# A change to a kernel

A Trainium2 kernel in Tile. Each change is traced through the code before it is run; then its result is given, and at the end why.

## The inputs

From the reference program:

~~~python
D_MODEL = 1024
BATCH = 1
SEQ = 256
DEPTH = 1
HEAD_DIM = 64
Q_BLOCK = 128
A_HEADS = 4
IDX_HEADS = 4
IDX_DIM = 32
DSA_TOPK = 256
B_HEADS = 4
N_NSA_KV = 6
CMP_BLOCK = 32
CMP_STRIDE = 16
CMP_HIDDEN = 256
SLC_BLOCK = 64
SLC_TOPN = 16
WINDOW = 512
FORCE_SCORE = 1e9
C_HEADS = 4
C_VDIM = 2 * HEAD_DIM
N_BUCKETS = 32
MAX_DISTANCE = 128
N_BIAS_HEADS = A_HEADS + B_HEADS + C_HEADS
N_EXPERTS = 32
TOP_K = 4
D_FF = D_MODEL
SWIGLU_LIMIT = 7.0
SWIGLU_ALPHA = 1.702
DN_ALPHA = (2 * DEPTH) ** 0.25
DN_BETA = (8 * DEPTH) ** -0.25
LN_EPS = 1e-5
A_W = A_HEADS * HEAD_DIM
B_W = B_HEADS * HEAD_DIM
C_W = C_HEADS * C_VDIM
IN_SIZES = (A_HEADS * HEAD_DIM, HEAD_DIM, HEAD_DIM,
            IDX_HEADS * IDX_DIM, IDX_DIM, IDX_HEADS,
            B_HEADS * HEAD_DIM, N_NSA_KV * HEAD_DIM, 3 * B_HEADS,
            C_HEADS * 2 * HEAD_DIM, C_HEADS * 2 * HEAD_DIM, C_W,
            3 * D_MODEL)
D_IN = sum(IN_SIZES)
kernel_name = "hybrid_dsa_nsa_diff_moe_deepnorm_adaln"
def setup_inputs(seed: int = 0) -> dict:
    key = jax.random.key(seed)
    ks = jax.random.split(key, 32)
    L, D = DEPTH, D_MODEL
    cmp_in = CMP_BLOCK * HEAD_DIM
    return {
        "x": _normal(ks[0], (BATCH, SEQ, D), 1.0),
        "c": _normal(ks[1], (BATCH, D), 1.0),
        "rel_bias": _normal(ks[2], (N_BUCKETS, N_BIAS_HEADS), 0.5),
        "mod_attn_w": _normal(ks[3], (L, D, 3 * D), 0.1 * D ** -0.5),
        "mod_attn_b": _normal(ks[4], (L, 3 * D), 0.02),
        "w_in": _normal(ks[5], (L, D, D_IN), D ** -0.5),
        "cmp_pos": _normal(ks[6], (L, 2, CMP_BLOCK, HEAD_DIM), 0.1),
        "cmp_w1": _normal(ks[7], (L, 2, cmp_in, CMP_HIDDEN), cmp_in ** -0.5),
        "cmp_w2": _normal(ks[8], (L, 2, CMP_HIDDEN, HEAD_DIM), CMP_HIDDEN ** -0.5),
        "diff_lambda": _normal(ks[9], (L, 4, HEAD_DIM), 0.1),
        "diff_norm_g": 1.0 + _normal(ks[10], (L, C_VDIM), 0.02),
        "w_branch_a": _normal(ks[11], (L, A_W, D), A_W ** -0.5),
        "w_branch_b": _normal(ks[12], (L, B_W, D), B_W ** -0.5),
        "w_branch_c": _normal(ks[13], (L, C_W, D), C_W ** -0.5),
        "w_out": _normal(ks[14], (L, D, D), DN_BETA * D ** -0.5),
        "ln1_g": 1.0 + _normal(ks[15], (L, D), 0.02),
        "ln1_b": _normal(ks[16], (L, D), 0.02),
        "mod_ffn_w": _normal(ks[17], (L, D, 3 * D), 0.1 * D ** -0.5),
        "mod_ffn_b": _normal(ks[18], (L, 3 * D), 0.02),
        "router_w": _normal(ks[19], (L, D, N_EXPERTS), D ** -0.5),
        "router_b": _normal(ks[20], (L, N_EXPERTS), 0.01),
        "exp_w_gu": _normal(ks[21], (L, N_EXPERTS, D, 2 * D_FF), D ** -0.5),
        "exp_b_gu": _normal(ks[22], (L, N_EXPERTS, 2 * D_FF), 0.02),
        "exp_w_down": _normal(ks[23], (L, N_EXPERTS, D_FF, D), DN_BETA * D_FF ** -0.5),
        "exp_b_down": _normal(ks[24], (L, N_EXPERTS, D), 0.02),
        "ln2_g": 1.0 + _normal(ks[25], (L, D), 0.02),
        "ln2_b": _normal(ks[26], (L, D), 0.02),
    }
def setup_inputs(seed=0):
    import zlib
    import numpy as np
    out = dict(_drawn_inputs(seed))
    spreads = {}
    factors = {'cmp_pos': 3.288,
     'diff_lambda': 5.356,
     'diff_norm_g': 6.158,
     'router_b': 4.155,
     'exp_b_gu': 8.0,
     'exp_b_down': 6.38,
     'ln2_g': 2.801,
     'ln2_b': 2.803}
    for name, (base, spread) in spreads.items():
        noise = np.random.default_rng([zlib.crc32(name.encode()), seed]).standard_normal(out[name].shape)
        drawn = base * np.exp(spread * noise) if base else spread * noise
        out[name] = __import__('jax').numpy.asarray(drawn.astype(out[name].dtype))
    for name, factor in factors.items():
        out[name] = (out[name] * factor).astype(out[name].dtype)
    return out
~~~

## The kernel

This version passes the check below. Parts that the changes do not touch are left out, as marked.

~~~python
import math
from contextlib import ExitStack
import numpy as np
import concourse.bass as bass
import concourse.tile as tile
from concourse import mybir
F32 = mybir.dt.float32
F32R = mybir.dt.float32r
I32 = mybir.dt.int32
AF = mybir.ActivationFunctionType
OP = mybir.AluOpType
AX = mybir.AxisListType
S = 256
D = 1024
NE = 32
LAM_INIT = 0.2
ALPHA = 2.0 ** 0.25
EPS = 1e-5
NEG = -1e30
TAKEN = -3e38
# ... lines 21 to 31 stand in the diff
    j = np.arange(128)[None, :]
    parts = [
        ("ident", (p == j)),
        ("upper", (p < j)),
        ("ones", np.ones((128, 128))),
        ("fold16", (p % 16 == np.arange(16)[None, :])),
        ("iota", np.where(j < CAP, j - BIG, 0.0) + 0 * p),
        ("iota64", np.arange(64)[None, :] - BIG + 0 * p),
        ("diag", np.where(j <= p, 0.0, NEG)),
# ... lines 41 to 47 stand in the diff
        ("side", (p // 64 == np.arange(2)[None, :])),
    ]
    first = ("upper", "fold16", "diag", "cmp0", "cmp1", "swap")
    groups = []
    for early in (False, True):
        at, arrays = 0, []
        for name, a in parts:
            if (name in first) == early:
# ... lines 56 to 61 left out
def _buckets():
# ... lines 63 to 65 left out
    nf = np.maximum(n, 1).astype(np.float32)
    large = 16 + (np.log(nf / np.float32(16)) / np.float32(math.log(8.0)) * np.float32(16)).astype(np.int32)
    b = np.where(n < 16, n, np.minimum(large, 31))
    one = np.zeros((33, 384), np.float32)
    one[b[d >= 0], v[d >= 0]] = 1.0
    one[32, d < 0] = NEG
    return one
class Stream:
# ... lines 74 to 105 stand in the diff
        self.todo.append((key, get, n, whole))
    def high(self, last):
        while self.highs <= min(last, 2 * len(self.todo) - 1):
            half = self.highs
            u, s = divmod(half, 2)
            key, get, n, whole = self.todo[u]
            if s == 0:
                self.cur = get()
            m = n // 2
            src = self.raw(self.cur[s] if isinstance(self.cur, tuple) else self.cur[:, s * m:(s + 1) * m])[:, :m]
            self.parts[half] = [src, None, None, m]
            self.highs += 1
            if s in whole:
                continue
            hi = self.parts[half][1] = self.rounded()
            self.nc.scalar.activation(hi[:, :m], src, AF.Copy)
    def low(self, last):
        while self.lows <= min(last, self.highs - 1):
            part = self.parts[self.lows]
            src, hi, _, m = part
            self.lows += 1
            if hi is None:
                continue
            part[2] = self.low_slot()
            self.nc.vector.tensor_sub(part[2][:, :m], src, hi[:, :m].bitcast(F32))
# ... lines 131 to 134 left out
    def use(self, key, s):
# ... lines 136 to 138 left out
        src, hi, lo, m = self.parts.pop(h)
# ... lines 140 to 142 left out
def body(tc, A, taps=None):
    nc = tc.nc
    ctx = ExitStack()
    V, ACT, PE, POOL = nc.vector, nc.scalar, nc.tensor, nc.gpsimd
    with ctx:
        wp = ctx.enter_context(tc.tile_pool(name="w", bufs=1))
        cp = ctx.enter_context(tc.tile_pool(name="const", bufs=1))
        psp = ctx.enter_context(tc.tile_pool(name="ps", bufs=8, space=bass.MemoryType.PSUM))
        dp = ctx.enter_context(tc.tile_pool(name="dram", bufs=1, space=bass.MemoryType.DRAM))
        ctx.enter_context(tc.manual_schedule(engines={mybir.EngineType.PE, mybir.EngineType.SP, mybir.EngineType.Pool}))
        W = Stream(nc, wp, 3)
        def ps():
            return psp.tile([128, 512], F32, tag="b", name="b")
        def mm(out, x, w, start, stop, **kw):
            PE.matmul(out, x, w, start=start, stop=stop, skip_group_check=True, **kw)
        def mm3(out, w, xh, xl, start, stop):
            mm(out, w[0], xh, start, False)
            mm(out, w[1], xh, False, False)
            mm(out, w[0], xl, False, stop)
        def mm3b(out, xh, xl, w, start, stop):
# ... lines 163 to 168 stand in the diff
            return (cst1 if early else cst)[:rows, at:at + n]
        eps = cp.tile([128, 1], F32, name="eps")
        V.memset(eps, EPS)
        scol = cp.tile([128, 8], F32, name="scol")
        pp = cp.tile([128, 2, 64], F32, name="pp")
        cnt = cp.tile([128, 32], F32, name="cnt")
        def s8(shape, name, dt=F32):
            return cp.tile(shape, dt, tag="s8", name=name, bufs=6)
        g2d = dp.tile([1, D], F32, name="g2d")
        modd = dp.tile([2, D], F32, name="modd")
        p1 = ExitStack()
        with p1:
            q = p1.enter_context(tc.tile_pool(name="p1", bufs=1))
            def s4(name, shape=(128, D)):
                return q.tile(list(shape), F32, tag="s4", name=name, bufs=9)
# ... lines 184 to 232 left out
            def g1_prepare(k):
# ... lines 234 to 239 left out
                junk = s4("junk")
                for s in (1, 0):
                    V.tensor_tensor_reduce(out=junk, in0=r[s], in1=srow, scale=0.5,
                                           scalar=mb[:, s * 8 + k:s * 8 + k + 1], op0=OP.mult, op1=OP.add,
                                           accum_out=mod[:, s * 8 + k:s * 8 + k + 1])
# ... lines 245 to 255 left out
                )):
                    hi = W.rounded()
                    lo = W.low_slot()
# ... lines 259 to 544 left out
                def half(n):
                    r = W.raw(A["modg"][r0 + n // 2][:, (n % 2) * D:(n % 2 + 1) * D])
                    V.scalar_tensor_tensor(state["a"], r, scol[:, n:n + 1],
                                           state["a"], op0=OP.mult, op1=OP.add)
# ... lines 549 to 554 left out
            def row(i, queue=POOL):
                t = s4("row")
                queue.dma_start(out=t, in_=A["rows"][i].partition_broadcast(128))
                return t
# ... lines 559 to 572 left out
                V.tensor_scalar(R["g2"][:, c], b, 1.0, None, op0=OP.add)
# ... lines 574 to 672 left out
            bias = {1: bias_tile(1), 0: bias_tile(0)}
# ... lines 674 to 706 left out
            def step_of(step):
# ... lines 708 to 726 left out
                def out():
                    nonlocal pending
                    if pending is not None:
                        gate_out(pending)
                        pending = None
# ... lines 732 to 741 left out
                def rows():
# ... lines 743 to 750 left out
                rows()
                product()
                finish()
# ... lines 754 to 761 stand in the diff
                    yb[dq] = [ps(), ps(), ps()]
                w = W.use(("br", dq), s)
                for g, (k0, k1) in enumerate(((0, 2), (2, 4), (4, 8))):
# ... lines 765 to 778 left out
            with tc.manual_schedule(engines={mybir.EngineType.DVE, mybir.EngineType.Activation}):
# ... lines 780 to 793 left out
                for i in range(2):
# ... lines 795 to 797 left out
                    b3 = b.rearrange("p (h t) -> p h t", h=4)
# ... lines 799 to 836 left out
                output(dq - 1)
                merge(dq)
            rest(len(rowtasks))
# ... lines 840 to 862 stand in the diff
            xnT = s8([128, 8, S], "xnT")
            h2 = s8([128, 2, D], "h2")
            x1 = s8([128, 2, D], "x1")
            lgT = s1("lgT", (32, S))
            lgb = ps()
            lg = lgb[:, 0:64].rearrange("p (i e) -> p i e", i=2)
            st, mv, rs = ([sm(f"{n}{i}", (128, w)) for i in range(2)] for n, w in (("st", 2), ("mv", 2), ("rs", 2)))
            halves = (slice(0, 512), slice(512, 1024))
# ... lines 871 to 895 stand in the diff
            def logits(i):
                for k in range(8):
                    mm(lgp[:32, i * 128:(i + 1) * 128], rwg[:, k], xnT[:, k, i * 128:(i + 1) * 128], False, k == 7)
                c = slice(i * 128, (i + 1) * 128)
                ACT.activation(lgT[:, c], lgp[:32, c], AF.Identity, bias=rb)
            def turn_logits(i):
                PE.transpose(lg[:, i], lgT[:, i * 128:(i + 1) * 128], C("ident", 32)[:, 0:32])
            ACT.activation(x1[:, 0, 0:2], eps.to_broadcast([128, 2]), AF.Sqrt)
# ... lines 904 to 910 stand in the diff
            spread(1)
            V.tensor_tensor(rwg, rw, cols[:, 0, :, None].to_broadcast([128, 8, 32]), OP.mult)
            V.tensor_add(rb, rb, lgp[:32, 256:257])
            turn_norm(0)
            norm(1)
# ... lines 916 to 930 stand in the diff
            left = sm("left", (128, 2))
            ex = sm("ex", (128, 2, 32))
# ... lines 933 to 935 left out
            fourth = v8[:, :, 3:4].to_broadcast([128, 2, 32])
            V.tensor_tensor(ex, lg, v8[:, :, 0:1].to_broadcast([128, 2, 32]), OP.subtract)
# ... lines 938 to 951 left out
            mm(b[:, 64:96], C("ones"), mask[:, 0], True, False)
            mm(b[:, 64:96], C("ones"), mask[:, 1], False, True)
            warm(4)
            V.tensor_mul(ex, ex, mask)
            V.tensor_reduce(es, ex, axis=AX.X, op=OP.add)
            V.reciprocal(es, es)
            V.tensor_tensor(pp[:, :, 32:64], ex, es[:, :, None].to_broadcast([128, 2, 32]), OP.mult)
            V.scalar_tensor_tensor(pp[:, :, 0:32], b[:, 0:64].rearrange("p (i e) -> p i e", i=2), -BIG, mask,
# ... lines 960 to 970 stand in the diff
                    engine.tensor_scalar(sel[:, i], C("iota"), src[:, i, p:p + 1], -float(past), op0=OP.subtract,
# ... lines 972 to 980 stand in the diff
        def at(table, t, f):
            table.setdefault(t, []).append(f)
        def run(table, t):
            for f in table.pop(t, []):
                f()
        class Group:
            def __init__(self, src, members, past=0):
# ... lines 988 to 1000 stand in the diff
                for s, (p, wide) in enumerate(self.members):
                    sel = self.sel[:, :, 128 * s:128 * s + 128]
# ... lines 1003 to 1016 stand in the diff
                        sel = self.sel[:, i, 0:width]
                        if nn == 2:
                            sel = self.sel[:, i].rearrange("p (s j) -> p s j", s=2)[:, :, 0:64]
                        mm(b[:, c * width:(c + 1) * width], tok[:, i, (2 * c2 + c) * 128:(2 * c2 + c + 1) * 128],
                           sel, i == 0, i == 1)
# ... lines 1022 to 1035 stand in the diff
            def slots(self, t):
                n = len(self.members)
                b = ps()
                for s in range(n):
                    for i in range(2):
                        PE.transpose(b[:, s * 256 + i * 128:s * 256 + i * 128 + 128],
                                     self.sel[:, i, s * 128:s * 128 + 128].bitcast(F32), C("ident"))
                at(side, t + 2, lambda: ACT.activation(
                    self.selT[:, 0:n], b[:, 0:n * 256].rearrange("p (s t) -> p s t", s=n), AF.Copy))
            def weights(self, t):
                n = len(self.members)
                b = ps()
                for s, (p, wide) in enumerate(self.members):
                    for i in range(2):
                        mm(b[:, 2 * s:2 * s + 2], self.sel[:, i, s * 128:s * 128 + 128], self.w(i, p), i == 0, i == 1)
                at(side, t + 2, lambda: V.tensor_reduce(self.wsl[:, 0:n], b[:, 0:2 * n].rearrange("p (s r) -> p s r", s=n),
# ... lines 1052 to 1057 stand in the diff
                        run(side, 0)
                self.slots(-2)
                self.weights(-2)
# ... lines 1061 to 1066 stand in the diff
                at(turn, rest + 2, lambda: self.weights(rest + 2))
        acc = []
        class Expert:
            def __init__(self, G, slot, key, pick, t0):
                self.G, self.slot, self.key, self.pick, self.t0 = G, slot, key, pick, t0
                self.gm, self.th, self.act, self.y = {}, {}, {}, {}
            def gate(self, f, v, width, t):
# ... lines 1074 to 1080 left out
            def weigh(self, y):
                wsl = self.G.wsl[:, self.slot:self.slot + 1]
                yh, yl = t2k("yh", 2, F32R), t2k("yl", 1, F32R)
                return (yh, yl, lambda: ACT.activation(yh, y, AF.Copy, scale=wsl),
                        lambda: V.scalar_tensor_tensor(yl, y, wsl, yh.bitcast(F32), op0=OP.mult, op1=OP.subtract))
            def begin_acc(self):
                if not acc:
                    acc.extend([[ps(), ps()], [ps(), ps()]])
        class Wide(Expert):
# ... lines 1090 to 1096 stand in the diff
                        self.b = ps()
# ... lines 1098 to 1107 stand in the diff
                        self.part(f, up, b)
                else:
                    kh, n = divmod(u - 8, 2)
# ... lines 1111 to 1124 stand in the diff
                t = self.t0 + 8 * f + 4 * up + 4
                if not up:
                    return self.gate(f, b, 512, t + 1)
                def finish():
                    gm, up = self.gm[f], self.th[f]
                    V.tensor_scalar(up, b, 7.0, -7.0, op0=OP.min, op1=OP.max)
                    V.scalar_tensor_tensor(gm, up, 1.0, gm, op0=OP.add, op1=OP.mult)
                at(side, t, finish)
                def turned():
# ... lines 1134 to 1142 stand in the diff
                yh, yl, high, low = self.weigh(self.y[n])
# ... lines 1144 to 1154 stand in the diff
                v, odd = divmod(h, 2)
# ... lines 1156 to 1162 stand in the diff
                        self.b = ps()
# ... lines 1164 to 1170 stand in the diff
                        self.part(f, b)
                else:
                    r = v - 8
                    if r == 0:
                        self.y = ps()
                    for k2 in range(2):
                        c = 2 * (r % 2) + k2
# ... lines 1178 to 1182 left out
            def part(self, f, b):
# ... lines 1184 to 1186 left out
                def turned():
# ... lines 1188 to 1200 left out
                    at(side, t + 2, begin)
                    at(side, t + 2, lambda: V.scalar_tensor_tensor(a[:, 0:256], th[:, 0:256], 1.0, gm[:, 0:256],
                                                                   op0=OP.add, op1=OP.mult))
                at(turn, t + 1, turned)
            def leave(self):
                t = self.t0 + 24
                yh, yl, high, low = self.weigh(self.y)
# ... lines 1208 to 1244 stand in the diff
        kcol = mp.tile([128, 2], F32, name="kcol")
# ... lines 1246 to 1262 stand in the diff
        at(turn, 2, lambda: G0.slots(2))
        at(turn, 3, lambda: G0.weights(3))
        def sort_1():
            kj = pq[:, 0]
            V.scalar_tensor_tensor(key, cnt, 32.0, C("key"), op0=OP.mult, op1=OP.add)
            V.scalar_tensor_tensor(kj, key, 1.0, C("id32"), op0=OP.mult, op1=OP.mult, accum_out=kcol[:, 0:1])
# ... lines 1269 to 1279 stand in the diff
            mm(b[0:1, 32:64], kcol[0:32, 0:1], perm[0:32], True, True)
            z = ps()
            for i in range(2):
# ... lines 1283 to 1290 stand in the diff
            for s in range(2):
                b = ps()
                rows = slice(32 * s, 32 * s + 32)
                for i in range(2):
                    mm(b[:, i * 32:i * 32 + 32], ppT[rows, i * 128:(i + 1) * 128], perm[rows], True, True,
                       tile_position=(32 * s, 0))
                def out(s=s, b=b):
                    b = b[:, 0:64].rearrange("p (i e) -> p i e", i=2)
                    if s:
                        half_weights(pqw, b)
                    else:
                        V.tensor_copy(pq, b)
# ... lines 1303 to 1306 left out
        def sort_4():
            bdn = acc_bias[0]
            for i in range(2):
                for n in range(2):
                    mm(acc[i][n], ppT[32:64, i * 128:(i + 1) * 128], bdn[32:64, n * 512:(n + 1) * 512], False, False,
                       tile_position=(32, 0))
        acc_bias = []
        at(first, 35, load_4)
        at(side, 0, sort_1)
        at(turn, 0, sort_2)
        at(turn, 2, sort_3)
# ... lines 1318 to 1382 stand in the diff
            ACT.activation(junk[i], rr[i], AF.Square, bias=mv[i][:, 0:1], accum_out=mv[i][:, 1:2])
            ACT.activation(rs[i][:, 0:1], mv[i][:, 1:2], AF.Sqrt, bias=eps[:], scale=1.0 / D)
        def finish(i, n, queue):
            r = rr[i][:, halves[n]]
            V.scalar_tensor_tensor(r, r, mv[i][:, 0:1], lng[:, halves[n]], op0=OP.add, op1=OP.mult)
            V.scalar_tensor_tensor(r, r, rs[i][:, 0:1], lnb[:, halves[n]], op0=OP.mult, op1=OP.add)
            queue.dma_start(out=A["out"][i][:, halves[n]], in_=r)
# ... lines 1390 to 1397 left out
        ACT.activation(r, r, AF.Identity, bias=rs[0][:, 1:2], scale=rs[0][:, 0:1])
# ... lines 1399 to 1428 left out
    at = np.cumsum([0, 256, 64, 64, 128, 32, 4, 256, 384, 12, 512, 512, 512, 3072])
# ... lines 1430 to 1472 left out
~~~

## The check

Each version is built for the chip and then run in the instruction-level simulator with its race detector on. The run must end, and the outputs must be finite and agree with the reference within bounds. A version can fail by a data race, a semaphore race, a deadlock, NaN or inf, wrong values, a read of memory that it has not written, or a refusal by the build. The simulator fills memory that was never written with NaN and refuses most reads of bytes that still belong to an earlier tile. Tile gives a tile its slot at its first write; tiles of one tag take their slots in the order in which the code first writes them, while other ready work may be reordered; a deadlock over slots is found when the kernel is built.

## Change 1, to the kernel above

~~~diff
--- before.py
+++ after.py
@@ -21,11 +21,13 @@
 BIG = 1000.0
 CAP = 128
 HALF = 64
-WIDE = 9
+FIXED = 2
+WIDE = 8
 RAW_BUFS = 10
 LOW_BUFS = 4
-RAW_MORE = 9
-AHEAD = 3
+RAW_MORE = 11
+PAIRS = 3
+AHEAD = 4
 CONSTS = {}
 def _constants():
     p = np.arange(128)[:, None]
@@ -41,7 +43,7 @@
         ("cmp0", np.where(16 * np.arange(32)[None, :] + 31 <= p, 0.0, NEG)),
         ("cmp1", np.where((16 * np.arange(32)[None, :] + 31 <= p + 128) & (np.arange(32)[None, :] < 15), 0.0, NEG)),
         ("iota32", np.arange(32)[None, :] + 0 * p),
-        ("key", 31 - np.arange(32)[None, :] + np.where(np.arange(32)[None, :] == 0, 1e6, 0) + 0 * p),
+        ("key", 31 - np.arange(32)[None, :] + np.maximum(FIXED - np.arange(32)[None, :], 0) * 1e6 + 0 * p),
         ("swap", (j == (p + 64) % 128)),
         ("id32", (p % 32 == np.arange(32)[None, :])),
         ("row", p),
@@ -74,32 +76,31 @@
     def __init__(self, nc, pool, ahead):
         self.nc, self.pool, self.ahead = nc, pool, ahead
         self.todo, self.highs, self.lows, self.parts, self.at = [], 0, 0, {}, {}
-        self.extra, self.splits, self.subs, self.count = None, 0, 0, 0
+        self.extra, self.big, self.count, self.turn = None, None, 0, True
     def raw(self, ap):
         r = self.slot()
         self.nc.sync.dma_start(out=r[:, :ap.shape[-1]], in_=ap)
         return r
-    def slot(self):
+    def slot(self, lasting=False):
         if self.extra is None:
             return self.pool.tile([128, 1024], F32, tag="raw", name="raw", bufs=RAW_BUFS)
-        n = self.count % (RAW_BUFS + RAW_MORE)
+        total = RAW_BUFS + 4 + LOW_BUFS + RAW_MORE + 2 * PAIRS if self.turn else RAW_BUFS
+        n = self.count % total
+        if lasting and n >= total - 2 * PAIRS:
+            self.count += total - n
+            n = 0
         self.count += 1
-        if n < RAW_BUFS:
-            return self.pool.tile([128, 1024], F32, tag="raw", name="raw", bufs=RAW_BUFS)
-        if n == RAW_BUFS + RAW_MORE - 1:
-            return self.extra.tile([128, 1024], F32, tag="raw3", name="raw", bufs=1)
-        return self.extra.tile([128, 1024], F32, tag="raw2", name="raw", bufs=RAW_MORE - 1)
+        for pool, tag, bufs in ((self.pool, "raw", RAW_BUFS), (self.pool, "hi", 4), (self.pool, "lo", LOW_BUFS),
+                                (self.extra, "raw2", RAW_MORE)):
+            if n < bufs:
+                return pool.tile([128, 1024], F32, tag=tag, name="raw", bufs=bufs)
+            n -= bufs
+        if n % 2 == 0:
+            self.pair = self.big([128, 2, 1024], "raw")
+        return self.pair[:, n % 2]
     def low_slot(self):
-        if self.extra is not None:
-            self.subs += 1
-            if self.subs % (LOW_BUFS + 1) < 1:
-                return self.extra.tile([128, 1024], F32R, tag="lo2", name="lo", bufs=1)
         return self.pool.tile([128, 1024], F32R, tag="lo", name="lo", bufs=LOW_BUFS)
     def rounded(self):
-        if self.extra is not None:
-            self.splits += 1
-            if self.splits % 5 < 1:
-                return self.extra.tile([128, 1024], F32R, tag="hi2", name="hi", bufs=1)
         return self.pool.tile([128, 1024], F32R, tag="hi", name="hi", bufs=4)
     def add(self, key, get, n=2048, whole=()):
         self.at[key] = len(self.todo)
@@ -163,6 +164,17 @@
             mm(out, xh, w[0], start, False)
             mm(out, xh, w[1], False, False)
             mm(out, xl, w[0], False, stop)
+        def add_units(key, half, wide):
+            def get(u):
+                if wide:
+                    return half(u, 0), half(u, 1)
+                if u < 8:
+                    f, r = divmod(u, 4)
+                    return tuple(half(4 * f + 2 * up + r // 2, r % 2) for up in range(2))
+                r = u - 8
+                return tuple(half(8 + 2 * (r // 2) + n, r % 2) for n in range(2))
+            for u in range(12):
+                W.add((key, u), lambda u=u: get(u), whole=(0, 1))
         cst = cp.tile([128, A["cst"].shape[1]], F32, name="cst")
         def C(name, rows=128):
             early, at, n = CONSTS[name]
@@ -754,8 +766,8 @@
             with tc.manual_schedule(engines={mybir.EngineType.DVE, mybir.EngineType.Activation}):
                 for step in range(n_maps + 4):
                     step_of(step)
-            for u in range(12):
-                W.add((0, u), lambda u=u: A["wexp"][0, u])
+            for p in range(FIXED):
+                add_units(p, lambda u, s, p=p: A["wexp"][p, u][:, s * D:(s + 1) * D], False)
             yb, mt = {}, {}
             def branch_half(dq, s):
                 if s == 0:
@@ -840,23 +852,15 @@
             lgp = ps()
             cols = sm("cols", (128, 2, 8))
             rwg = s1("rwg", (128, 8, 32))
-            bgr = s8([128, D], "bgr")
-            bgu = s8([128, D], "bgu", F32R)
-            for s in range(4):
-                nc.sync.dma_start(out=bgr[32 * s:32 * s + 32, :], in_=A["bgu"][s // 2])
-            ACT.activation(bgu, bgr, AF.Copy)
-            for s in (1, 3):
-                r = slice(32 * s, 32 * s + 32)
-                V.tensor_sub(bgu[r], bgr[r], bgu[r].bitcast(F32))
-            R["ln1g"], R["ln1b"] = row(4, nc.sync), row(5, nc.sync)
-            xr = [s4("xr") for _ in range(2)]
+            xr = s8([128, 2, D], "xr")
             for i in range(2):
-                nc.sync.dma_start(out=xr[i], in_=A["x"][i])
+                nc.sync.dma_start(out=xr[:, i], in_=A["x"][i])
             for n, t in enumerate((R["G2"], R["B2"])):
                 POOL.dma_start(out=modd[n:n + 1], in_=t[0:1])
             POOL.dma_start(out=cols, in_=modd.rearrange("n (k p) -> p n k", p=128))
             W.ahead = 1
             output(3)
+            W.high(2 * W.at[0, 0] + RAW_BUFS - 1)
             for k in range(8):
                 mm(lgp[:32, 256:257], rw[:, k], cols[:, 1, k:k + 1], k == 0, k == 7)
             ctx.enter_context(tc.manual_schedule(engines={mybir.EngineType.DVE, mybir.EngineType.Activation}))
@@ -871,25 +875,25 @@
             def add(i, n):
                 r, c = x1[:, i], halves[n]
                 V.tensor_mul(r[:, c], yo[i][n], R["g1h"][:, c])
-                V.scalar_tensor_tensor(r[:, c], xr[i][:, c], ALPHA, r[:, c], op0=OP.mult, op1=OP.add,
+                V.scalar_tensor_tensor(r[:, c], xr[:, i, c], ALPHA, r[:, c], op0=OP.mult, op1=OP.add,
                                        accum_out=st[i][:, n:n + 1])
             def spread(i):
                 V.tensor_scalar(mv[i][:, 0:1], st[i][:, 0:1], st[i][:, 1:2], -1.0 / D, op0=OP.add, op1=OP.mult)
-                ACT.activation(xr[i], x1[:, i], AF.Square, bias=mv[i][:, 0:1], accum_out=mv[i][:, 1:2])
+                ACT.activation(xr[:, i], x1[:, i], AF.Square, bias=mv[i][:, 0:1], accum_out=mv[i][:, 1:2])
                 ACT.activation(rs[i][:, 0:1], mv[i][:, 1:2], AF.Sqrt, bias=eps[:], scale=1.0 / D)
             def norm(i):
                 V.reciprocal(rs[i][:, 0:1], rs[i][:, 0:1])
                 V.tensor_mul(rs[i][:, 1:2], mv[i][:, 0:1], rs[i][:, 0:1])
                 for c in halves:
-                    ACT.activation(xr[i][:, c], x1[:, i, c], AF.Identity, bias=rs[i][:, 1:2], scale=rs[i][:, 0:1])
+                    ACT.activation(xr[:, i, c], x1[:, i, c], AF.Identity, bias=rs[i][:, 1:2], scale=rs[i][:, 0:1])
             def modulate(i):
-                V.tensor_mul(h2[:, i], xr[i], R["G2"])
+                V.tensor_mul(h2[:, i], xr[:, i], R["G2"])
                 V.tensor_add(h2[:, i], h2[:, i], R["B2"])
             def turn_norm(i):
                 for g in range(2):
                     b = ps()
                     for c in range(4):
-                        PE.transpose(b[:, c * 128:(c + 1) * 128], xr[i][:, (4 * g + c) * 128:(4 * g + c + 1) * 128],
+                        PE.transpose(b[:, c * 128:(c + 1) * 128], xr[:, i, (4 * g + c) * 128:(4 * g + c + 1) * 128],
                                      C("ident"))
                     ACT.activation(xnT[:, 4 * g:4 * g + 4, i * 128:(i + 1) * 128],
                                    b.rearrange("p (c t) -> p c t", c=4), AF.Copy)
@@ -904,7 +908,6 @@
             add(0, 0)
             add(0, 1)
             spread(0)
-            W.high(2 * W.at[0, 0] + 1)
             add(1, 0)
             norm(0)
             add(1, 1)
@@ -916,15 +919,10 @@
             modulate(0)
             logits(0)
             turn_norm(1)
-            W.high(2 * W.at[0, 0] + 2)
             turn_logits(0)
             logits(1)
             turn_logits(1)
             modulate(1)
-            W.low(2 * W.at[0, 0] + 1)
-            for i in range(2):
-                POOL.tensor_tensor(x1[:, i], xr[i], R["ln1g"], OP.mult)
-                POOL.tensor_tensor(x1[:, i], x1[:, i], R["ln1b"], OP.add)
             warm(8)
             v8 = sm("v8", (128, 2, 8))
             gt4, eq4, pre, mask = (sm(n, (128, 2, 32)) for n in ("gt4", "eq4", "pre", "mask"))
@@ -960,11 +958,13 @@
                                    op0=OP.add, op1=OP.mult)
             V.tensor_copy(cnt, b[:, 64:96])
         mp = ctx.enter_context(tc.tile_pool(name="moe", bufs=1, reuse_waits="tile"))
-        W.extra, W.subs, W.splits, W.count = mp, 2, 3, 3
+        W.extra, W.big, W.count = mp, s8, RAW_BUFS
         def t2k(name, bufs, dt=F32):
             return mp.tile([128, 512], dt, tag=name, name=name, bufs=bufs)
-        for name, bufs in (("ah", 2), ("al", 2), ("yh", 2)):
-            t2k(name, bufs)
+        bgr = W.slot()
+        bgu = mp.tile([128, D], F32R, name="bgu")
+        for s in range(4):
+            nc.sync.dma_start(out=bgr[32 * s:32 * s + 32, :], in_=A["bgu"][s // 2])
         def choose(sel, src, p, past, engine=POOL):
             for i in range(2):
                 if past:
@@ -972,9 +972,9 @@
                                          op1=OP.is_equal)
                 else:
                     engine.tensor_scalar(sel[:, i], C("iota"), src[:, i, p:p + 1], None, op0=OP.is_equal)
-        def choose_64(sel, src, p):
+        def choose_64(sel, src, p, engine=POOL):
             for i in range(2):
-                POOL.tensor_scalar(sel[:, i].rearrange("p (r j) -> p r j", r=2),
+                engine.tensor_scalar(sel[:, i].rearrange("p (r j) -> p r j", r=2),
                                    C("iota64")[:, None, :].to_broadcast([128, 2, 64]), src[:, i, p:p + 1], None,
                                    op0=OP.is_equal)
         first, side, last, turn = {}, {}, {}, {}
@@ -988,13 +988,13 @@
                 self.src, self.members, self.past = src, members, past
                 self.wide = [s for s, (p, wide) in enumerate(members) if wide]
                 self.narrow = [s for s, (p, wide) in enumerate(members) if not wide]
-                self.X, self.pickN = None, {}
+                self.pickN = {}
+                self.width = 128 * len(self.wide) + 64 * len(self.narrow)
+            def x(self, s):
+                a = 128 * s if s in self.wide else 128 * len(self.wide) + 64 * self.narrow.index(s)
+                return self.X[:, :, a:a + (128 if s in self.wide else 64)]
             def choose(self, engine=POOL):
-                if self.wide and self.X is None:
-                    X = s8([128, 2, 8, 128], "X", F32R)
-                    self.X = [X[:, 0], X[:, 1]]
-                if self.narrow:
-                    self.XN = mp.tile([128, 8, 2, HALF], F32, tag="XN", name="XN", bufs=2)
+                self.X = mp.tile([128, 8, 192], F32, tag="X", name="X", bufs=2)
                 self.sel = mp.tile([128, 2, 256], F32R, tag="sel", name="sel", bufs=1)
                 self.selT = mp.tile([128, 2, 256], F32R, tag="selT", name="selT", bufs=1)
                 self.wsl = mp.tile([128, 2], F32, tag="wsl", name="wsl", bufs=2)
@@ -1003,14 +1003,17 @@
                     if wide:
                         choose(sel, self.src, p, self.past, engine)
                     else:
-                        self.pickN[s] = mp.tile([128, 128], F32R, tag="pickN", name="pickN", bufs=4)
-                        POOL.tensor_copy(self.pickN[s].rearrange("p (e s) -> p e s", e=2),
-                                         pick[:, :, p:p + 1].to_broadcast([128, 2, 64]))
-                        choose_64(sel, self.src, p)
+                        choose_64(sel, self.src, p, engine)
+            def biases(self):
+                for s in self.narrow:
+                    p = self.members[s][0]
+                    self.pickN[s] = mp.tile([128, 128], F32R, tag="pickN", name="pickN", bufs=4)
+                    POOL.tensor_copy(self.pickN[s].rearrange("p (e s) -> p e s", e=2),
+                                     pick[:, :, p:p + 1].to_broadcast([128, 2, 64]))
             def gather(self, t, c2, s):
                 tok = (tokh, tokl)[s]
                 nw, nn = len(self.wide), len(self.narrow)
-                width = 128 * nw + 64 * nn
+                width = self.width
                 b = ps()
                 for c in range(2):
                     for i in range(2):
@@ -1022,14 +1025,11 @@
                 bv = b[:, 0:2 * width].rearrange("p (c w) -> p c w", c=2)
                 k = slice(2 * c2, 2 * c2 + 2)
                 def out():
-                    if nw:
-                        ACT.activation(self.X[s][:, k], bv[:, :, 0:128], AF.Copy)
-                    if nn:
-                        x = self.XN[:, k, 0:nn].rearrange("p c m j -> p c (m j)")
-                        if s == 0:
-                            V.tensor_copy(x, bv[:, :, 128 * nw:])
-                        else:
-                            V.tensor_add(x, bv[:, :, 128 * nw:], x)
+                    x = self.X[:, k, 0:width]
+                    if s == 0:
+                        ACT.activation(x, bv, AF.Copy)
+                    else:
+                        V.tensor_add(x, bv, x)
                 at(side, t + 2, out)
             def w(self, i, p):
                 return (pqw if self.src is pq else ppw)[:, i, p]
@@ -1052,6 +1052,7 @@
                                                         axis=AX.X, op=OP.add))
             def now(self):
                 self.choose()
+                self.biases()
                 for c2 in range(4):
                     for s in range(2):
                         self.gather(-2, c2, s)
@@ -1061,6 +1062,7 @@
                 run(side, 0)
             def plan(self, t, gathers, rest):
                 at(side, t, self.choose)
+                at(side, t, self.biases)
                 for n, x in enumerate(gathers):
                     at(turn, x, lambda x=x, n=n: self.gather(x, n // 2, n % 2))
                 at(turn, rest, lambda: self.slots(rest))
@@ -1090,7 +1092,6 @@
             def step(self, h):
                 u, s = divmod(h, 2)
                 w = W.use((self.key, u), s)
-                X = self.G.X
                 if u < 8:
                     c, kh = divmod(u, 2)
                     if kh == 0 and s == 0:
@@ -1098,10 +1099,7 @@
                     b = self.b
                     for k2 in range(2):
                         k = 4 * kh + 2 * s + k2
-                        hi, lo = w(k2 * 512, 512)
-                        mm(b, X[0][:, k], hi, k == 0, False)
-                        mm(b, X[0][:, k], lo, False, False)
-                        mm(b, X[1][:, k], hi, False, False)
+                        mm(b, self.G.x(self.slot)[:, k], w(k2 * 512, 512), k == 0, False)
                     if kh == 1 and s == 1:
                         f, up = divmod(c, 2)
                         mm(b, self.pick[:, up].to_broadcast([128, 128]), bgu[:, f * 512:(f + 1) * 512], False, True)
@@ -1111,14 +1109,9 @@
                     if kh == 0 and s == 0:
                         self.y[n] = ps()
                     y = self.y[n]
-                    ah, al = self.act[kh]
                     for k2 in range(2):
                         a = slice((2 * s + k2) * 128, (2 * s + k2 + 1) * 128)
-                        st, end = (kh, s, k2) == (0, 0, 0), (kh, s, k2) == (1, 1, 1)
-                        hi, lo = w(k2 * 512, 512)
-                        mm(y, ah[:, a], hi, st, False)
-                        mm(y, ah[:, a], lo, False, False)
-                        mm(y, al[:, a], hi, False, end)
+                        mm(y, self.act[kh][:, a], w(k2 * 512, 512), (kh, s, k2) == (0, 0, 0), (kh, s, k2) == (1, 1, 1))
                     if kh == 1 and s == 1:
                         self.leave(n)
             def part(self, f, up, b):
@@ -1134,9 +1127,8 @@
                     z = ps()
                     for j in range(4):
                         PE.transpose(z[:, j * 128:(j + 1) * 128], self.gm[f][:, j * 128:(j + 1) * 128], C("ident"))
-                    ah, al = self.act[f] = t2k("ah", 2, F32R), t2k("al", 2, F32R)
-                    at(first, t + 2, lambda: ACT.activation(ah, z, AF.Copy))
-                    at(last, t + 2, lambda: V.tensor_sub(al, z, ah.bitcast(F32)))
+                    a = self.act[f] = t2k("an", 2)
+                    at(first, t + 2, lambda: ACT.activation(a, z, AF.Copy))
                 at(turn, t + f, turned)
             def leave(self, n):
                 t = self.t0 + 22 + 2 * n
@@ -1144,11 +1136,9 @@
                 at(side, t, high)
                 at(side, t + 1, low)
                 def scatter():
-                    self.begin_acc()
                     for i in range(2):
                         for yy in (yh, yl):
-                            mm(acc[i][n], self.G.selT[:, self.slot, i * 128:(i + 1) * 128], yy,
-                               self.t0 == 0 and self.key == 0 and yy is yh, False)
+                            mm(acc[i][n], self.G.selT[:, self.slot, i * 128:(i + 1) * 128], yy, False, False)
                 at(turn, t + 1, scatter)
         class Narrow(Expert):
             def step(self, h):
@@ -1156,7 +1146,7 @@
                 if not odd:
                     return
                 w = [W.use((self.key, v), s) for s in range(2)]
-                XN = self.G.XN[:, :, self.G.narrow.index(self.slot)]
+                X = self.G.x(self.slot)
                 if v < 8:
                     f, r = divmod(v, 4)
                     if r == 0:
@@ -1164,7 +1154,7 @@
                     b = self.b
                     for k2 in range(2):
                         for e in range(2):
-                            mm(b[64 * e:64 * e + 64], XN[:, 2 * r + k2], w[e](k2 * 512, 512), r + k2 == 0, False,
+                            mm(b[64 * e:64 * e + 64], X[:, 2 * r + k2], w[e](k2 * 512, 512), r + k2 == 0, False,
                                tile_position=(0, 64 * e))
                     if r == 3:
                         mm(b, self.G.pickN[self.slot], bgu[:, f * 512:(f + 1) * 512], False, True)
@@ -1208,37 +1198,37 @@
                 at(side, t, high)
                 at(side, t + 1, low)
                 def scatter():
+                    self.begin_acc()
                     for i in range(2):
                         for yy in (yh, yl):
                             for n in range(2):
                                 rows = slice(64 * n, 64 * n + 64)
                                 mm(acc[i][n], self.G.selT[rows, self.slot, i * 128:(i + 1) * 128],
-                                   yy[rows], False, False, tile_position=(64 * n, 0))
+                                   yy[rows], self.t0 == 0 and yy is yh, False, tile_position=(64 * n, 0))
                 at(turn, t + 1, scatter)
         def sweep(experts, total, base):
             for t in range(total + 2):
                 run(first, t)
-                W.high(base + t + AHEAD + 1)
+                W.high(base + t + AHEAD)
                 run(side, t)
-                W.low(base + t + AHEAD)
                 run(last, t)
                 if t < total:
                     experts[t // 24].step(t % 24)
                 run(turn, t)
-        G0 = Group(pp, [(0, True)])
+        G0 = Group(pp, [(1, False), (0, False)])
         G0.choose(V)
-        W.high(2 * W.at[0, 0] + 4)
-        W.low(2 * W.at[0, 0] + 4)
+        W.high(2 * W.at[0, 0] + AHEAD)
+        ACT.activation(bgu, bgr, AF.Copy)
+        for s in (1, 3):
+            r = slice(32 * s, 32 * s + 32)
+            V.tensor_sub(bgu[r], bgr[r], bgu[r].bitcast(F32))
         for g in range(2):
             b = ps()
             for c in range(4):
                 for i in range(2):
                     mm(b[:, c * 128:(c + 1) * 128], h2[:, i, (4 * g + c) * 128:(4 * g + c + 1) * 128],
-                       G0.sel[:, i, 0:128].bitcast(F32), i == 0, i == 1)
-            b3 = b.rearrange("p (c w) -> p c w", c=4)
-            k = slice(4 * g, 4 * g + 4)
-            ACT.activation(G0.X[0][:, k], b3, AF.Copy)
-            V.tensor_sub(G0.X[1][:, k], b3, G0.X[0][:, k].bitcast(F32))
+                       G0.sel[:, i].bitcast(F32).rearrange("p (s j) -> p s j", s=2)[:, :, 0:64], i == 0, i == 1)
+            ACT.activation(G0.X[:, 4 * g:4 * g + 4, 0:128], b.rearrange("p (c w) -> p c w", c=4), AF.Copy)
         tokh = s8([128, 2, D], "tokh", F32R)
         tokl = s8([128, 2, D], "tokl", F32R)
         key = mp.tile([128, 32], F32, name="key")
@@ -1246,17 +1236,14 @@
         perm = mp.tile([128, 32], F32, name="perm")
         pick = mp.tile([128, 2, 32], F32R, name="pick")
         pqw = mp.tile([128, 2, 32, 2], F32R, name="pqw")
-        ppw = mp.tile([128, 2, 1, 2], F32R, name="ppw")
+        ppw = mp.tile([128, 2, FIXED, 2], F32R, name="ppw")
         def half_weights(w, src):
             V.tensor_scalar(w[:, :, :, 0], src, 0.5, None, op0=OP.mult)
             V.scalar_tensor_tensor(w[:, :, :, 1], src, 0.5, w[:, :, :, 0].bitcast(F32), op0=OP.mult, op1=OP.subtract)
-        one0 = mp.tile([128, 2, 1], F32R, name="one0")
         order = mp.tile([1, 33], I32, name="order")
-        flag = mp.tile([1, 2], F32, name="flag")
+        flag = mp.tile([1, 3], F32, name="flag")
         ppT = mp.tile([64, S], F32, name="ppT")
         pq = mp.tile([128, 2, 32], F32, name="pq")
-        for e in range(2):
-            V.tensor_scalar(one0[:, e], C("id32")[:, 0:1], C("side")[:, e:e + 1], None, op0=OP.mult)
         for i in range(2):
             at(last, 1 + i, lambda i=i: ACT.activation(tokh[:, i], h2[:, i], AF.Copy))
             at(last, 2 + i, lambda i=i: V.tensor_sub(tokl[:, i], h2[:, i], tokh[:, i].bitcast(F32)))
@@ -1269,11 +1256,15 @@
             V.scalar_tensor_tensor(kj, key, kcol[:, 0:1], C("ones")[:, 0:32], op0=OP.is_gt, op1=OP.mult,
                                    accum_out=kcol[:, 1:2])
             V.tensor_scalar(perm, C("iota32"), kcol[:, 1:2], None, op0=OP.is_equal)
-            half_weights(ppw, pp[:, :, 32:33])
+            half_weights(ppw, pp[:, :, 32:32 + FIXED])
             for e in range(2):
                 V.tensor_scalar(pick[:, e], perm, C("side")[:, e:e + 1], None, op0=OP.mult)
             V.tensor_reduce(flag[:, 0:1], cnt[0:1, :], axis=AX.X, op=OP.max)
             V.tensor_scalar(flag[:, 0:1], flag[:, 0:1], float(CAP), None, op0=OP.is_gt)
+            V.tensor_reduce(flag[:, 1:2], cnt[0:1, 0:FIXED], axis=AX.X, op=OP.max)
+            V.tensor_scalar(flag[:, 1:2], flag[:, 1:2], float(HALF), None, op0=OP.is_gt)
+            V.tensor_tensor(flag[:, 0:1], flag[:, 0:1], flag[:, 1:2], OP.max)
+            G0.biases()
         def sort_2():
             b = ps()
             mm(b[0:1, 0:32], C("row", 32), perm[0:32], True, True)
@@ -1283,8 +1274,8 @@
                 PE.transpose(z[:64, i * 128:(i + 1) * 128], pp[:, i], C("ident"))
             def out():
                 V.tensor_copy(order[:, 0:32], b[0:1, 0:32])
-                V.tensor_scalar(flag[:, 1:2], b[0:1, 32 + WIDE:33 + WIDE], 32.0 * (HALF + 1), None, op0=OP.is_ge)
-                V.tensor_tensor(order[:, 32:33], flag[:, 0:1], flag[:, 1:2], OP.max)
+                V.tensor_scalar(flag[:, 2:3], b[0:1, 32 + WIDE:33 + WIDE], 32.0 * (HALF + 1), None, op0=OP.is_ge)
+                V.tensor_tensor(order[:, 32:33], flag[:, 0:1], flag[:, 2:3], OP.max)
                 ACT.activation(ppT, z[:64, 0:256], AF.Copy)
             at(side, 1, out)
         def sort_3():
@@ -1318,65 +1309,85 @@
         at(turn, 39, sort_4)
         def rank_of(p):
             return nc.sync.value_load(order[0:1, p:p + 1], min_val=0, max_val=NE - 1)
-        def add_units(key, p, wide):
+        def add_place(key, p, wide):
             state = {}
-            def get(u):
+            def half(u, s):
                 if "r" not in state:
                     state["r"] = rank_of(p)
-                def half(u, s):
-                    return A["wexp"][bass.ds(state["r"], 1), u][:, :, s * D:(s + 1) * D].rearrange("a p c -> p (a c)")
-                if wide:
-                    return half(u, 0), half(u, 1)
-                if u < 8:
-                    f, r = divmod(u, 4)
-                    return tuple(half(4 * f + 2 * up + r // 2, r % 2) for up in range(2))
-                r = u - 8
-                return tuple(half(8 + 2 * (r // 2) + n, r % 2) for n in range(2))
-            for u in range(12):
-                W.add((key, u), lambda u=u: get(u), whole=() if wide else (0, 1))
-        few = list(range(WIDE, NE))
+                return A["wexp"][bass.ds(state["r"], 1), u][:, :, s * D:(s + 1) * D].rearrange("a p c -> p (a c)")
+            add_units(key, half, wide)
+        few, many = list(range(WIDE, NE)), list(range(FIXED, WIDE))
         groups = [G0]
-        for a in range(1, WIDE):
-            groups.append(Group(pq, [(a, True), (few.pop(0), False)]))
-            groups.append(Group(pq, [(few.pop(0), False) for _ in range(min(2, len(few)))]))
-        places = [(G0, 0)] + [(G, s) for G in groups[1:] for s in reversed(range(len(G.members)))]
-        assert len(places) == NE and not few
+        while few:
+            pair = [(few.pop(0), False), (few.pop(0), False)]
+            groups.append(Group(pq, pair))
+            if many:
+                groups.append(Group(pq, [(many.pop(0), True), (few.pop(0), False)]))
+        places = [(G, s) for G in groups for s in reversed(range(len(G.members)))]
+        assert len(places) == NE and not many
         experts = []
         for n, (G, s) in enumerate(places):
             p, wide = G.members[s]
-            if n:
-                add_units(p, p, wide)
-            experts.append((Wide if wide else Narrow)(G, s, p, one0 if n == 0 else pick[:, :, p:p + 1], 24 * n))
+            if n >= FIXED:
+                add_place(p, p, wide)
+            experts.append((Wide if wide else Narrow)(G, s, p, pick[:, :, p:p + 1], 24 * n))
         for n, (G, s) in enumerate(places):
             nxt = groups.index(G) + 1
             if nxt < len(groups) and s == 0:
                 t = 24 * n
-                if n == 0:
-                    groups[nxt].plan(t + 4, [t + x for x in (6, 8, 10, 12, 14, 16, 18, 20)], t + 29)
-                else:
-                    groups[nxt].plan(t - 4, [t + 1 + 3 * x for x in range(8)], t + 29)
-        sweep(experts, 24 * len(experts), 2 * W.at[0, 0])
-        lnr = s8([128, 2048], "lnr")
-        lng, lnb = lnr[:, :D], lnr[:, D:]
-        nc.sync.dma_start(out=lng, in_=A["rows"][6].partition_broadcast(128))
-        nc.sync.dma_start(out=lnb, in_=A["rows"][7].partition_broadcast(128))
-        g2 = mp.tile([128, D], F32, tag="XN", name="g2", bufs=2)
-        nc.sync.dma_start(out=g2, in_=g2d.partition_broadcast(128))
+                groups[nxt].plan(t - 4, [t + 1 + 3 * x for x in range(8)], t + 29)
+        spread_rows = {}
+        def load_rows():
+            r = spread_rows["in"] = W.slot()
+            nc.sync.dma_start(out=r[0:8], in_=A["rows"])
+            nc.sync.dma_start(out=r[8:9], in_=g2d)
+        def spread_row(j, n):
+            b = ps()
+            mm(b, C("ident", 9)[:, j:j + 1].to_broadcast([9, 128]), spread_rows["in"][0:9, n * 512:(n + 1) * 512],
+               True, True)
+            return b
+        def first_norm(n, j, op):
+            b = spread_row(j, n)
+            def out():
+                for i in range(2):
+                    x = xr[:, i, n * 512:(n + 1) * 512]
+                    V.tensor_tensor(x, x, b, op)
+            return out
+        def keep_row(j, n):
+            b = spread_row(j, n)
+            if n == 0:
+                spread_rows[j] = W.slot(lasting=True)
+            return lambda: ACT.activation(spread_rows[j][:, n * 512:(n + 1) * 512], b, AF.Copy)
+        def plan_rows(t, f, *args):
+            at(turn, t, lambda: at(side, t + 2, f(*args)))
+        end = 24 * len(experts)
+        at(first, 60, load_rows)
+        at(first, end - 30, load_rows)
+        for n in range(2):
+            plan_rows(64 + 4 * n, first_norm, n, 4, OP.mult)
+            plan_rows(66 + 4 * n, first_norm, n, 5, OP.add)
+            for m, j in enumerate((6, 7, 8)):
+                plan_rows(end - 26 + 6 * n + 2 * m, keep_row, j, n)
+        sweep(experts, end, 2 * W.at[0, 0])
+        lng, lnb, g2 = (spread_rows[j] for j in (6, 7, 8))
         more = nc.values_load(order[0:1, 32:33], min_val=0, max_val=1)
+        W.turn = False
         with tc.If(more > 0):
-            for p, past in [(p, CAP) for p in range(8)] + [(p, HALF) for p in range(WIDE, 16)]:
-                add_units(("more", p), p, True)
+            for p, past in ([(p, HALF + n * CAP) for p in range(FIXED) for n in range(2)]
+                            + [(p, CAP) for p in range(FIXED, WIDE)] + [(p, HALF) for p in range(WIDE, 17)]):
+                key = ("more", p, past)
+                add_place(key, p, True)
                 G = Group(pq, [(p, True)], past)
-                G.X = groups[-2].X
                 G.now()
-                sweep([Wide(G, 0, ("more", p), pick[:, :, p:p + 1], 0)], 24, 2 * W.at[("more", p), 0])
-        rr, junk = ([W.slot() for _ in range(2)] for _ in range(2))
+                sweep([Wide(G, 0, key, pick[:, :, p:p + 1], 0)], 24, 2 * W.at[key, 0])
+        W.turn = True
+        rr, junk = ([W.slot(lasting=True) for _ in range(2)] for _ in range(2))
         st, mv, rs = ([mp.tile([128, 2], F32, tag=t, name=t, bufs=2) for _ in range(2)] for t in ("st", "mv", "rs"))
         halves = (slice(0, 512), slice(512, 1024))
         def add(i, n):
             r, c = rr[i], halves[n]
             V.tensor_mul(r[:, c], acc[i][n], g2[:, c])
-            V.scalar_tensor_tensor(r[:, c], x1[:, i, c], ALPHA, r[:, c], op0=OP.mult, op1=OP.add,
+            V.scalar_tensor_tensor(r[:, c], xr[:, i, c], ALPHA, r[:, c], op0=OP.mult, op1=OP.add,
                                    accum_out=st[i][:, n:n + 1])
         def spread(i):
             V.tensor_scalar(mv[i][:, 0:1], st[i][:, 0:1], st[i][:, 1:2], -1.0 / D, op0=OP.add, op1=OP.mult)
~~~

### Trace

1. The diff in its own order.
- Constants: `FIXED = 2`, `WIDE = 8`, `RAW_MORE = 11`, `PAIRS = 3`, `AHEAD = 4`; the `key` constant lifts experts 0 and 1.
- `Stream.slot` rotates over tags `raw` 10, `hi` 4, `lo` 4, `raw2` 11 and three `s8` pairs. `raw3`, `hi2` and `lo2` go.
- `add_units` makes every weight half unsplit. Experts 0 and 1 are queued by fixed index.
- `xr` becomes one `s8` tile, and ten halves are loaded early. `bgr`/`bgu` move later, and the Pool ln1 work goes.
- `Group` gets one F32 `X` of two buffers, with pick tiles made in `biases`.
- Wide uses plain F32 operands and tag `an`. Narrow opens `acc`.
- G0 has two narrow members; `ppw` and `flag` widen; the places are reordered.
- Rows are spread by matmul. The overflow list is new, and `rr`/`junk` use lasting slots.

2. Sorting. For j = 0 and 1 the key gains 2e6 and 1e6; the rest is at most 256·32 + 31 = 8223. Sums stay below 2^24, so fp32 holds them exactly, as the Trainium skill's VectorE page gives for integer values. Ranks 0 and 1 are therefore experts 0 and 1, which agrees with `A["wexp"][p, u]` and with G0 reading `pp` columns 0 and 1.

3. Places. `few` holds 8..31 (24 entries) and `many` holds 2..7 (6). Six trips take 2 + 1 narrow and 1 wide each, leaving 6 narrow, or three more pairs. Places are 2 + 6·4 + 3·2 = 32, so the assertion holds. The first experts are p = 0, 1, 9, 8, 10, 2. Units are queued in that same order, so half 24n + h matches `experts[t // 24].step(t % 24)`.

4. Does any slot go short in program order? Halves 0..9 fill `raw`. `W.count` is 10, so `bgr` takes index 10, a `hi` tile. At t = 6 half 10 gets index 11. The first pair index, 29, is half 28, loaded at t = 24. The `s8` tiles printed by then are `xnT`, `h2`, `x1`, `xr`, `tokh`, `tokl`: six. `xnT` is last read by `logits`, `x1` by `norm`, `h2` by `tokl` at t = 3. Three are dead and three pairs are needed. A pair's second half follows on the next slot, so `self.pair` is fresh. The ring closes.

5. Early load: are ten `raw` tiles free? `W.high(2 * W.at[0, 0] + RAW_BUFS - 1)` follows `output(3)`, the last printed branch consumer. Whether an unseen line keeps a `raw` tile is not printed. `low` skips parts whose `hi` is None, so dropping `W.low` loses no operand. The lines of `use` are left out, but Narrow already called its result with unsplit parts, and Wide now calls it the same way.

6. Lasting slots. Assume `load_4` takes one. `load_rows` at t = 60 and 738 take one each. At turn 742, halves up to 746 are loaded, so row 6 takes index 751, 751 mod 35 = 16, a `lo` tile. Rows 7 and 8 take 754 and 757, residues 19 and 22, both `raw2`. The remaining halves end at index 774, before these residues recur. The conditional part adds 19 sweeps of 24, 456 slots, all `raw`. The count becomes 1231, residue 6, so `rr` and `junk` take four `raw` tiles of ten. One more slot in `load_4` moves one of them into `hi`. No tag is exhausted.

7. Group buffers. G1 chooses at t = 20; G0's `sel` is last read at turn 3. G1 gathers at 25..46 into the second `X`. `selT` is rewritten at side 55, and expert 1 scatters at turn 24 + 24 + 1 = 49. `pickN` needs two for G0 and two for G1, and has four. G0's picks are written at the end of `sort_1`, after `pick`, and first read in step 7. Widths: two narrow give 128, wide plus narrow 192, and X rows hold 192; `x(s)` offsets agree with the gather's column order.

8. PSUM accumulation. The first scatter is at turn 25, with `start` for `yh` on each of four separate banks; `sort_4` adds at turn 39. The PSUM page says a first matmul clears its whole bank over the quadrants written; each bank is opened once, with 128 output partitions. In a bank, `yl` and later matmuls use `False`. Conditional Wide sweeps with t0 = 0 also use `False`, so they do not clear it.

9. Do the row spreads overfill the four rotating banks? They live from t to side t + 2, one at a time, at 64..72 and end−26..end−14. G2's gathers begin at 73, and the last group's gathers end at end−50. Near t = 65 the load is `y`, one `b`, one `z` and the spread: four at most by the printed times. Part of Narrow's timing is left out, so this is close but not exceeded in print.

10. Row values. Partitions 0..7 come from `A["rows"]`, partition 8 from `g2d`, and the matmul reads 0..8 only. Column j of the nine-row identity selects row j. `first_norm` multiplies by row 4 before adding row 5 for each half (sides 66, 68, then 70, 72). `xr` was last needed by `modulate` and `turn_norm`, before the sweep. Each `tensor_tensor` has one PSUM input, which is legal. The shape of `A["rows"]` is left out; indices up to 7 fit eight rows.

11. Operand kinds. Wide multiplies F32 `X` by F32 weights, then adds F32R `pick` by F32R `bgu`, the pair Narrow forms too. `an` is F32 against F32 weights. For f = 1 `an` is written at t0 + 19, before step 20 reads it. `bgu` is written over all 128 partitions before the subtractions on rows 32..63 and 96..127.

12. Overflow coverage. Fixed experts run past 64 and 192, covering 256 tokens. Ranks 2..7 run past 128. Ranks 8..16 run past 64: with 1024 assignments at most 15 sorted experts exceed 64, which is ranks 2..16. Rank 8 or lower can hold at most 1024/7 = 146 tokens, below 192. `flag` takes all three conditions.

13. Space. `raw2` and the old `raw3`/`hi2`/`lo2` go from 44 to 44 KiB in total. `XN` 8 becomes `X` 12, `bgu` adds 4, and `ah`+`al` 8 become `an` at most 4. Growth is at most about 4 KiB before the removal of `one0`; if Narrow already holds `an`, it is near zero. The full total cannot be formed from the printed lines.

14. Weighing. No printed line gives a fault. The riskiest new access is the `s8` pair, reusing slots of `xnT`, `x1` and `h2`; it closes because `xr` now carries the residual and `tokl[:, i]` at t = 3 is the last read of `h2`. Remaining exposure is space, the four rotating PSUM banks and the unseen lines. The forecast is that the version passes.

Verdict before the run: it passes the check (chance of passing: 73 in 100).

### Result

The version passed the check. It also gave the right result on a Trainium2 chip.

## Why change 1 passed

A near version deadlocked:

~~~text
DeadlockException: Deadlock detected!
Tile raw_9359 (needed by I-9287, BassTileConditionalBlock from kernel.py::1375) is waiting for a slot of tag 'raw2' of pool 'moe' (bufs=11); only 2 of that tag's slots are held (by raw_9119, raw_9141), but this control-flow block can't start until as many are free as its body uses.
If the tiles on a line above must be live at the same time, raise bufs= for their tag or give some of them another tag.
  line 1478, in kernel: with _tile.TileContext(nc) as tc:
~~~

From that version to this one:

~~~diff
--- before.py
+++ after.py
@@ -77,5 +77,5 @@
         self.nc, self.pool, self.ahead = nc, pool, ahead
         self.todo, self.highs, self.lows, self.parts, self.at = [], 0, 0, {}, {}
-        self.extra, self.big, self.count, self.pairs = None, None, 0, PAIRS
+        self.extra, self.big, self.count, self.turn = None, None, 0, True
     def raw(self, ap):
         r = self.slot()
@@ -85,7 +85,7 @@
         if self.extra is None:
             return self.pool.tile([128, 1024], F32, tag="raw", name="raw", bufs=RAW_BUFS)
-        total = RAW_BUFS + 4 + LOW_BUFS + RAW_MORE + 2 * self.pairs
+        total = RAW_BUFS + 4 + LOW_BUFS + RAW_MORE + 2 * PAIRS if self.turn else RAW_BUFS
         n = self.count % total
-        if lasting and n >= total - 2 * self.pairs:
+        if lasting and n >= total - 2 * PAIRS:
             self.count += total - n
             n = 0
@@ -1372,7 +1372,8 @@
         lng, lnb, g2 = (spread_rows[j] for j in (6, 7, 8))
         more = nc.values_load(order[0:1, 32:33], min_val=0, max_val=1)
-        W.pairs = 0
+        W.turn = False
         with tc.If(more > 0):
-            for p, past in [(0,64),(2,128)]:
+            for p, past in ([(p, HALF + n * CAP) for p in range(FIXED) for n in range(2)]
+                            + [(p, CAP) for p in range(FIXED, WIDE)] + [(p, HALF) for p in range(WIDE, 17)]):
                 key = ("more", p, past)
                 add_place(key, p, True)
@@ -1380,4 +1381,5 @@
                 G.now()
                 sweep([Wide(G, 0, key, pick[:, :, p:p + 1], 0)], 24, 2 * W.at[key, 0])
+        W.turn = True
         rr, junk = ([W.slot(lasting=True) for _ in range(2)] for _ in range(2))
         st, mv, rs = ([mp.tile([128, 2], F32, tag=t, name=t, bufs=2) for _ in range(2)] for t in ("st", "mv", "rs"))
~~~

The change could most easily have broken at `with tc.If(more > 0):`. The rows for `lng, lnb, g2` are held in ring slots when it is reached and are read only after it.

The message states the deciding rule: the block "can't start until as many are free as its body uses". With one slot assumed for `load_4`, the rows have residues 16, 19 and 22 of 35, one `lo` tile and two `raw2` tiles. The two tiles the message names, `raw_9119` and `raw_9141`, are likely rows 7 and 8.

The near version set `W.pairs = 0` before the block. The ring was then 10 + 4 + 4 + 11 = 29, and its two sweeps of 24 halves took 48 slots, so the body used all 11 `raw2` slots. Two of them could not be freed, because their readers stand behind the block.

This version sets `W.turn = False`, so `else RAW_BUFS` gives a ring of 10. Every weight load in the block takes tag `raw`, where no row lies. The halves are whole, so `high` and `low` take no `hi` or `lo` there either. `W.turn = True` comes back before `rr` and `junk`.

The trace in hindsight. The forecast was right. Step 6 decided it: it put two rows in `raw2`, which fits the message, and found the block's 456 slots "all `raw`". It tested exhaustion only, never the block's demand for free slots, and step 14 named the `s8` pair as the riskiest access.

Step 11 is false in "`an` is written at t0 + 19": `t` is t0 + 16 for f = 1, so `at(first, t + 2` is t0 + 18, still before step 20.

Step 6 assumed one slot in `load_4`. Steps 5, 9, 10 and 13 rested partly on left-out lines about `raw` tiles, banks, the `rows` shape and space. The pass settles that the build found space and slots, those of the rotating PSUM banks included.

To carry over. When a slot ring rotates over several tags, compare each tag that a conditional block's body takes with the tiles held across that block and read only after it: besides their slots, the tag must have as many slots as the body uses before the block can start.
